# A change to a kernel

A Trainium2 kernel in raw Bass. Each change is traced through the code before it is run; then its result is given, and at the end why.

## The inputs

From the reference program:

~~~python
D_MODEL = 1024
BATCH = 1
SEQ = 1024
DEPTH = 1
CHUNK = 64
N_MIXERS = 3
N_HEADS = 16
HEAD_DIM = D_MODEL // N_HEADS
Q_BLOCK = 128
SG_CHUNK = 128
SG_WIDTH = D_MODEL
SG_GROUPS = 8
SG_GROUP_DIM = SG_WIDTH // SG_GROUPS
CONV_WIDTH = 31
D_FF = 4 * D_MODEL
N_A = (DEPTH + 2) // N_MIXERS
N_B = (DEPTH + 1) // N_MIXERS
N_C = DEPTH // N_MIXERS
EPS = 1e-6
D_MIX = D_MODEL
D_POOL = D_MIX // 4
POOL_WINDOWS = (2, 4, 8, 16)
N_POOL_GROUPS = len(POOL_WINDOWS)
POOL_GROUP = D_POOL // N_POOL_GROUPS
D_RWKV = D_MIX - D_POOL
HEAD_SIZE = 64
N_RWKV_HEADS = D_RWKV // HEAD_SIZE
D_DECAY_LORA = 64
D_AAA_LORA = 64
D_GATE_LORA = 128
D_RWKV_IN = 3 * D_RWKV + D_DECAY_LORA + D_AAA_LORA + D_GATE_LORA
D_IN = D_POOL + D_RWKV_IN
N_GROUPS = 4
EXPERTS_PER_GROUP = 8
N_EXPERTS = N_GROUPS * EXPERTS_PER_GROUP
TOP_K = 2
D_EXPERT = D_MODEL // 4
ROW_BLOCK = 128
LN_EPS = 1e-5
LNX_EPS = 64e-5
DEEPNORM_ALPHA = (2.0 * DEPTH) ** 0.25
DEEPNORM_BETA = (8.0 * DEPTH) ** -0.25
def setup_inputs(seed=0):
    out = dict(first_inputs(seed))
    for name, value in second_inputs(seed + 1).items():
        if name != "x":
            out[name + "_2"] = value
    return out
def setup_inputs(seed=0):
    import zlib
    import numpy as np
    out = dict(_drawn_inputs(seed))
    spreads = {}
    factors = {'norm_mix': 4.219,
     'fox_q_norm': 5.695,
     'fox_k_norm': 6.257,
     'a0_2': 4.622,
     'k_k_2': 23.644,
     'k_a_2': 3.193,
     'lnx_b_2': 28.92,
     'ln1_b_2': 3.768,
     'router_group_b_2': 4.998,
     'router_expert_b_2': 7.635,
     'ln2_b_2': 5.52,
     'w_up_2': 4.148,
     'lnx_g_2': 3.401}
    for name, (base, spread) in spreads.items():
        noise = np.random.default_rng([zlib.crc32(name.encode()), seed]).standard_normal(out[name].shape)
        drawn = base * np.exp(spread * noise) if base else spread * noise
        out[name] = __import__('jax').numpy.asarray(drawn.astype(out[name].dtype))
    for name, factor in factors.items():
        out[name] = (out[name] * factor).astype(out[name].dtype)
    return out
~~~

## The kernel

This version passes the check below. Parts that the changes do not touch are left out, as marked.

~~~python
from contextlib import ExitStack
import concourse.bass as bass
from concourse import mybir
F32 = mybir.dt.float32
BF16 = mybir.dt.bfloat16
I32 = mybir.dt.int32
U32 = mybir.dt.uint32
ALU = mybir.AluOpType
ACT = mybir.ActivationFunctionType
AX = mybir.AxisListType
P = 128
S = 1024
D = 1024
# ... lines 14 to 16 left out
HEADS = 16
# ... lines 18 to 30 left out
    def sb(self, name, shape, dt=F32):
        return self.stack.enter_context(self.nc.sbuf_tensor(f"{self.tag}_{name}", shape, dt))
    def ps(self, name, shape, dt=F32):
        return self.stack.enter_context(self.nc.psum_tensor(f"{self.tag}_{name}", shape, dt))
    def sem(self, name):
        handle = self.stack.enter_context(self.nc.semaphore(f"{self.tag}_{name}"))
        USED.append(handle)
        return handle
# ... lines 39 to 52 left out
def constants(nc, scope):
# ... lines 54 to 58 left out
    with Scope(nc, "cst") as c, nc.Block() as block:
        cleared = c.sem("cleared")
# ... lines 61 to 80 left out
        last = nc.tensor.matmul(pmod[:, m:m + 1], lhsT=acc[m // KT][:, (m % KT) * P:(m % KT + 1) * P],
                                rhs=ones[:, 0:1], start=True, stop=True)
# ... lines 83 to 86 left out
def first_columns_of_modulation(nc, dve, bank, cols, modc, finished):
    shift, scale = turned_rows(bank)
    bias, norm = KT, 7 * KT
# ... lines 90 to 97 left out
def modulation_columns(nc, dve, pmod, cols, n, modc, finished):
    bias, norm = KT + 3 * n * KT, KT + (6 + n) * KT
# ... lines 100 to 106 left out
def stage_norm_qkv(nc, x, cols1, w_ada, w_f, b_f, w_qkv, qk_gain, main, xres, modc, cols, silu, hT, wf, fb, ss, f_rows, gates, norm, gain, ident):
# ... lines 108 to 118 left out
    BLOCKS_OF = {"c11": (0, 0), "c22": (1, 1), "c21": (1, 0), "c12": (0, 1)}
    SQUARES = ("c11", "c22", "c21", "c12")
    with Scope(nc, "qkv") as s:
# ... lines 122 to 124 left out
        ps = s.ps("ps", [P, 8, NB])
# ... lines 126 to 167 left out
        with nc.Block() as block:
# ... lines 169 to 188 left out
            def _(pe):
                def product(c, i, name):
# ... lines 191 to 197 left out
                    t1, t2 = i * P, NB + i * P
# ... lines 199 to 214 left out
                def turn(r):
# ... lines 216 to 280 left out
            def _(act):
                def squares(c, i, name):
# ... lines 283 to 286 left out
                    t2, n2 = BLOCKS_OF[name]
# ... lines 288 to 329 left out
                for k in ON_ACT:
                    nc.scalar.activation(hT[:, k, :], hT[:, k, :], ACT.Identity, scale=modc[:, 0, 0, k:k + 1],
                                         bias=modc[:, 0, 1, k:k + 1]).then_inc(shifted_a, 1)
# ... lines 333 to 349 left out
            def _(dve):
# ... lines 351 to 370 left out
                def block_of(c, i, name):
                    t2, n2 = BLOCKS_OF[name]
# ... lines 373 to 377 left out
                def reduce_squares(c, i, name):
                    t2, n2 = BLOCKS_OF[name]
# ... lines 380 to 522 left out
        self.at = {}
    def add(self, *key):
        self.at[key] = len(self.at)
# ... lines 526 to 549 left out
def stage_attention(nc, x, xres, qkv, norm, gain, tail, f_rows, w_ada, w_o, silu, ada_acc, ident, ident16, future16):
    first = attention_turns()
    with Scope(nc, "att") as s:
# ... lines 553 to 560 left out
        wa = s.sb("wa", [P, 2, D])
        score = s.ps("score", [P, 4, NB])
        turn = s.ps("turn", [P, 2, NB])
# ... lines 564 to 578 left out
        with nc.Block() as block:
# ... lines 580 to 755 left out
            def _(act):
# ... lines 757 to 775 left out
                def exps(g, h):
# ... lines 777 to 779 left out
                    nc.scalar.activation(logits[g % 2][:, h, 0:(i + 1) * P], logits[g % 2][:, h, 0:(i + 1) * P], ACT.Exp,
                                         scale=-1.0, bias=nmax[:, g % 4, h, last:last + 1],
# ... lines 782 to 803 left out
            def _(pool):
                def stage(p):
                    for w in range(2):
                        heads = slice(w * HEADS + 2 * p, w * HEADS + 2 * p + 2)
# ... lines 808 to 825 left out
def finish_pass(nc, dve, C, gate, xres, t1, ended, base, copied):
# ... lines 827 to 832 left out
    def row(c, t, n, from_step):
        cs = slice(n * NB, (n + 1) * NB)
        dve.wait_ge(ended, from_step)
        scaled = step(nc.vector.tensor_tensor(c, c, gate[:, cs], ALU.mult))
# ... lines 837 to 866 left out
def stage_out_mlp(nc, main, tail, early, w1, w2, w_head, xres, ada_acc, b_ada, cols, modc, gates, ones, ident):
# ... lines 868 to 872 left out
    with Scope(nc, "mlp") as s:
# ... lines 874 to 878 left out
        ps = s.ps("ps", [P, 8, NB])
# ... lines 880 to 918 left out
        up, down, taken, part, squared = s.sem("up"), s.sem("down"), s.sem("taken"), s.sem("part"), s.sem("squared")
# ... lines 920 to 974 left out
        with nc.Block() as block:
# ... lines 976 to 1018 left out
            def _(pe):
# ... lines 1020 to 1024 left out
                def out_product(q, name):
# ... lines 1026 to 1028 left out
                    t1, t2 = 2 * q, 2 * q + 1
# ... lines 1030 to 1033 left out
                    rows, cols_of = {"m1": (main[:, t1, 0:NB], WO11), "m2": (main[:, t1, NB:D], WO21), "m5": (OS1, OT1),
# ... lines 1035 to 1102 left out
                def down_product(g, j, name):
                    t1, t2 = ((2 * (g % 2) + e) * P for e in range(2))
# ... lines 1105 to 1108 left out
                    T, S = down_sum[j % 2][0:3], down_sum[j % 2][3]
# ... lines 1110 to 1174 left out
            def _(act):
# ... lines 1176 to 1192 left out
                def take_h(half, c):
                    act.wait_ge(turned, half * KT + c + 1)
                    b = turn_bank(c) if half else 4 + c % 4
                    nc.scalar.activation(hT[:, c, half * NB:(half + 1) * NB], ps[:, b, :], ACT.Identity,
                                         scale=modc[:, 1, 0, c:c + 1], bias=modc[:, 1, 1, c:c + 1]).then_inc(h_taken, 1)
# ... lines 1198 to 1240 left out
            def _(dve):
                def sums_of(n):
                    A11, A12, A21, A22 = (w1s[:, n % 2, k0:k0 + HK, f * P:(f + 1) * P]
                                          for f, k0 in ((0, 0), (0, HK), (1, 0), (1, HK)))
                    S = [sums[n % 2][:, i, :].rearrange("p (k f) -> p k f", k=HK) for i in range(4)]
# ... lines 1246 to 1271 left out
                def add(n, name, out, product, other):
                    dve.wait_ge(up, up_at(n, product))
# ... lines 1274 to 1296 left out
                def down_sums(g, j, i, x):
                    at = FPAIRS * g + j
                    T, S = down_sum[j % 2][0:3], down_sum[j % 2][3]
# ... lines 1300 to 1309 left out
                    else:
                        dve.wait_ge(up, 7 * FPAIRS * (g // 2 + 1))
# ... lines 1312 to 1317 left out
                    else:
                        t1, t2 = ((2 * (g % 2) + e) * P for e in range(2))
# ... lines 1320 to 1450 left out
PAIRS = 6
HS = 64
NPAR = 10
MU_R, MU_K, MU_V, W0, A0, K_K, K_A, R_K, LNX_G, LNX_B = range(NPAR)
WIN = 64
WPAIRS = S // P // 2
LEVELS = 6
# ... lines 1458 to 1461 left out
class Steps:
    def __init__(self, sem, names):
        self.sem, self.names = sem, names.split()
    def at(self, i, name):
        return i * len(self.names) + self.names.index(name) + 1
class Early:
    def __init__(self, scope, par_all):
        self.par_all = par_all
        self.ws = scope.sb("ws", [P, 3, KT, P])
        self.up = scope.sb("up", [P, 3, P])
        self.gains = scope.sb("gains", [P, PAIRS * P])
        self.cst = scope.sb("cst", [P, 4 + LEVELS + 1, WIN])
        self.head_of = scope.sb("head_of", [P, 2])
        self.keep = scope.sb("keep", [P, 2 * P])
def stage_pool(nc, main, tail, early, head_cols, pool_w, inv_count, lora_in, gate, xres, y_dram, ident, pre, A):
# ... lines 1477 to 1479 left out
    with Scope(nc, "pool") as s:
# ... lines 1481 to 1484 left out
        ps = s.ps("ps", [P, 8, NB])
# ... lines 1486 to 1493 left out
        mm, copied, cleared, ended = s.sem("mm"), s.sem("copied"), s.sem("cleared"), s.sem("ended")
# ... lines 1495 to 1498 left out
        with nc.Block() as block:
            @block.sync
            def _(sp):
                sp.dma_start(hc[:], head_cols).then_inc(c_in, 16)
                sp.dma_start(pw[:], pool_w).then_inc(c_in, 16)
                sp.dma_start(ic[:], inv_count).then_inc(c_in, 16)
                sp.dma_start(pre.par_all[:], A["unit_cols"]).then_inc(pre_in, 16)
                sp.dma_start(pre.up[:], A["lora_up"][0]).then_inc(pre_in, 16)
# ... lines 1507 to 1509 left out
                sp.dma_start(pre.head_of[:], A["head_consts"]).then_inc(pre_in, 16)
# ... lines 1511 to 1553 left out
            def _(act):
                def take(half, n):
                    act.wait_ge(mm, place(half, n) + 1)
                    nc.scalar.copy(z[:, n, PAD + half * NB:PAD + (half + 1) * NB], ps[:, place(half, n), :]).then_inc(copied, 1)
                def scale_pooled(half, n):
                    i = 2 * half + POOLED.index(n)
                    act.wait_ge(pooled, i + 1)
                    nc.scalar.activation(mixed[:, n, half * NB:(half + 1) * NB], ps[:, i, :], ACT.Identity,
                                         scale=hc[:, 2 + n:3 + n]).then_inc(scaled, 1)
                for n in GROUP_ORDER:
                    take(0, n)
                for c in range(KT):
                    act.wait_ge(x_turned, c + 1)
                    nc.scalar.copy(xT[:, c, 0:NB], ps[:, 4 + c % 4, :]).then_inc(x_taken, 1)
# ... lines 1568 to 1570 left out
                nc.scalar.activation(lora_in[:, 1, :], lora_in[:, 1, :], ACT.Sigmoid).then_inc(bent, 1)
                act.wait_ge(lora, 4)
                nc.scalar.activation(lora_in[0:HS, 0, :], lora_in[0:HS, 0, :], ACT.Tanh).then_inc(bent, 1)
# ... lines 1574 to 1582 left out
            def _(dve):
# ... lines 1584 to 1618 left out
                nc.vector.memset(z[:, :, 0:PAD], 0.0).then_inc(cleared, 1)
                nc.vector.memset(acc[:, :, 0:PAD], 0.0).then_inc(cleared, 1)
                dve.wait_ge(ended, 15)
                dve.wait_ge(cleared, 2)
# ... lines 1623 to 1630 left out
def stage_rwkv(nc, ps, main, tail, early, pre, w_rkv, lora_up, ln_rows, lora_in, w_mix, ident):
    UT = 2 * P
    UNITS = PAIRS * WPAIRS
    NW = UT // WIN
    HALVES = P // WIN
    MID = WIN // 2 - 1
    TOP = LEVELS - 1
# ... lines 1638 to 1646 stand in the diff
        Z = s.sb("Z", [P, 3, UT + 1])
        rkv = s.sb("rkv", [P, 3, UT])
        R, K, V = (rkv[:, n, :] for n in range(3))
        T0, LW, L, LM, SA, AG, RK, KK, SQ, EP, EN, EX = (
            early[:, n * UT:(n + 1) * UT] for n in range(12))
        ends = s.sb("ends", [P, NW + 1])
# ... lines 1653 to 1659 stand in the diff
        KB = s.sb("KB", [P, 2, 2, P])
        tm = s.sb("tm", [P, 2, 3, P])
        GM = tail[:, 1536:2560].rearrange("p (h w n c) -> p h w n c", h=2, w=2, n=4)
        TI = tail[:, 0:256].rearrange("p (u c) -> p u c", u=4)
        TX = tail[:, 256:512].rearrange("p (u c) -> p u c", u=4)
# ... lines 1665 to 1675 left out
        mv = s.sb("mv", [P, 4, 2])
        rstd = s.sb("rstd", [P, 3, 4])
        def mixed(u):
            n = min(u, UNITS - 1)
            return mixT[:, 2 + n // WPAIRS, n % WPAIRS * UT:(n % WPAIRS + 1) * UT]
# ... lines 1681 to 1697 stand in the diff
        pe_y = Steps(s.sem("pe_norm"), "back")
        act_y = Steps(s.sem("act_norm"), "y_root n0 n1 n2 n3")
        dve_y = Steps(s.sem("dve_norm"), "s0 s1 s2 s3 a0 a1 a2 a3 y_eps y_inv y_nb y_out")
        pool_y = Steps(s.sem("pool_norm"), "y_g y_bv")
        pool_a = Steps(s.sem("pool_make"), "rk")
        def units():
            return [(2 * h + w, w, h) for h in range(2) for w in range(2)]
        def rows(e):
            return slice(e * WIN, (e + 1) * WIN)
        def heads(h):
            return slice(h * HS, (h + 1) * HS)
# ... lines 1709 to 1714 left out
        def wait(eng, steps, unit, name):
            if not (isinstance(unit, int) and unit < 0):
                eng.wait_ge(steps.sem, steps.at(unit, name))
        def each_unit(eng, body, around_last=None):
            for q in range(-1, UNITS + 1):
                last = q % WPAIRS == WPAIRS - 1
                nxt = q + 1 < UNITS
# ... lines 1722 to 1726 left out
        with nc.Block() as block:
            @block.sync
            def _(sp):
                for n in range(2):
                    sp.dma_start(main[:, :, D + n * NB:D + (n + 1) * NB], w_mix[n]).then_inc(mix_in, 16)
                for p in range(1, PAIRS):
                    for n in (1, 0, 2):
                        sp.wait_ge(pe_a.sem, pe_a.at((p - 1) * WPAIRS + WPAIRS - 1, "rkv"[n]))
                        sp.dma_start(ws[:, n, :, :], w_rkv[p][:, n, :, :]).then_inc(w_in[n], 16)
                        if n == 0:
                            sp.wait_ge(pe_a.sem, pe_a.at((p - 1) * WPAIRS + WPAIRS - 1, "g"))
                            sp.dma_start(up[:], lora_up[p]).then_inc(up_in, 16)
                sp.wait_ge(mix_in, 32)
                sp.wait_ge(pe_a.sem, pe_a.at(UNITS - 1, "g"))
                for n in range(2):
                    sp.dma_start(lora_in[:, n, :], ln_rows[n].partition_broadcast(P)).then_inc(rows_in, 16)
                sp.wait_ge(rows_in, 32)
            @block.tensor
            def _(pe):
                A_BANK, B_BANK = 6, 7
                def body(q, col, new_pair, prev, win, nxt):
# ... lines 1748 to 1760 stand in the diff
                        for k in range(KT):
                            last = nc.tensor.matmul(ps[:, B_BANK, 0:UT], lhsT=ws[:, 1, k, :], rhs=columns(k, slice(0, P)),
                                                    start=(k == 0), stop=(k == KT - 1))
                        last.then_inc(pe_a.sem, 1)
                    def project(n, halves):
# ... lines 1766 to 1768 left out
                        if 0 in halves:
                            if new_pair:
                                pe.wait_ge(w_in[n], 16 * new_pair)
                            if n == 0:
                                wait(pe, act_a, u, "a")
                            else:
                                wait(pe, act_a, u, "g")
                                if win:
# ... lines 1777 to 1782 stand in the diff
                        if 2 * KT - 1 in halves:
                            last.then_inc(pe_a.sem, 1)
                    def gram(w):
                        for n in range(2):
                            at = (2 * w + n) * 2 * WIN
                            for i, h, e in quarters(w):
                                last = nc.tensor.matmul(ps[rows(e), 2 + h, at:at + 2 * WIN].rearrange("p (a b) -> p a b", a=2),
                                                        lhsT=KB[heads(h), w, 1 - n, rows(e)],
                                                        rhs=AR[heads(h), u % 2, :, w * P + e * WIN:w * P + (e + 1) * WIN],
                                                        start=True, stop=True)
# ... lines 1793 to 1803 stand in the diff
                                                     V[:, w * P:(w + 1) * P])):
                                last = nc.tensor.transpose(ps[:, w, n * P:(n + 1) * P], src, ident[:])
# ... lines 1806 to 1813 stand in the diff
                        wait(pe, act_w, y, "y1")
                        nc.tensor.matmul(ps[:, B_BANK, UT:2 * UT], lhsT=up[:, 2, :], rhs=lora_in[:, 1, bass.ds(col, UT)],
                                         start=True, stop=True).then_inc(pe_a.sem, 1)
                        project_keys()
                    if win:
                        wait(pe, act_w, q, "b3")
                        wait(pe, dve_w, q, "gk")
                        for i, w, h, e, to in crossed():
# ... lines 1822 to 1838 stand in the diff
                            project(2, range(0, 1))
                        if l == 4:
                            project(2, range(4, 8))
                        if l == 5:
                            if prev:
                                if nxt:
                                    wait(pe, dve_a, u, "n2")
                                elif win:
                                    wait(pe, dve_w, q, "bon")
# ... lines 1848 to 1862 left out
                    for l in range(1, LEVELS):
                        if win:
                            wait(pe, dve_w, q, f"ti{l - 1}")
# ... lines 1866 to 1868 left out
                            last.then_inc(pe_w.sem, 1)
                        between(l)
                        if win:
                            wait(pe, act_w, q, f"x{l}")
                            if l == 1:
                                wait(pe, act_w, q, "tx_1")
                            else:
                                wait(pe, dve_w, q, f"tx{l - 1}")
                            if l == TOP and nxt:
                                wait(pe, dve_a, u, "r_z")
# ... lines 1879 to 1885 left out
                            last.then_inc(pe_w.sem, 1)
                        behind(l)
                    project(2, range(13, 16))
                    if not win:
                        if nxt:
                            wait(pe, dve_a, u, "R")
                            for w in range(2):
                                last = gram(w)
                            last.then_inc(pe_a.sem, 1)
                        return
                    wait(pe, dve_w, q, f"tx{TOP}")
                    wait(pe, act_w, q, "aw1")
                    if prev:
                        wait(pe, dve_y, y, "y_out")
                    elif nxt:
                        wait(pe, dve_a, u, "n2")
                    for tile in range(2):
# ... lines 1903 to 1906 left out
                        last.then_inc(pe_w.sem, 1)
# ... lines 1908 to 1929 left out
                    def e_state(n):
# ... lines 1931 to 1933 left out
                        last.then_inc(pe_w.sem, 1)
                    def y_state(n):
                        for h in range(2):
                            last = nc.tensor.matmul(y_out(h, n // HALVES, n % HALVES), lhsT=QT[heads(h), n, :], rhs=ST[heads(h), n, :],
                                                    start=False, stop=True)
                        return last
                    if nxt:
                        wait(pe, act_a, u, "v")
                    else:
                        wait(pe, act_w, y, "y1")
                    y_from_v(0)
                    wait(pe, act_w, q, "gh0")
                    e_from_v(0)
                    wait(pe, act_w, q, "gh1")
                    for w in range(2):
                        for i, h, e in quarters(w):
# ... lines 1950 to 1956 stand in the diff
                            last = nc.tensor.matmul(ps[heads(h), e, w * HS:(w + 1) * HS], lhsT=GH[rows(e), i, 0, :],
                                                    rhs=tm[rows(e), w, 0, heads(h)], start=True, stop=True)
                    last.then_inc(pe_w.sem, 1)
                    y_from_h(0)
                    e_from_h(0).then_inc(pe_w.sem, 1)
                    wait(pe, act_w, q, "z")
# ... lines 1963 to 1985 stand in the diff
                        gram(1).then_inc(pe_a.sem, 1)
# ... lines 1987 to 1993 stand in the diff
                        wait(pe, act_w, UNITS - 1, "y1")
                        wait(pe, dve_w, UNITS - 1, "st3")
                        wait(pe, dve_y, (PAIRS - 1) * WPAIRS, "y_out")
# ... lines 1997 to 2003 stand in the diff
            def _(act):
                def body(q, col, new_pair, prev, win, nxt):
                    u, y = q + 1, q - 1
                    def make(*args, **kw):
                        if nxt:
                            nc.scalar.activation(*args, **kw).then_inc(act_a.sem, 1)
                    def copy(steps, dst, src):
                        nc.scalar.copy(dst, src).then_inc(steps.sem, 1)
                    def bank(b):
                        return ps[:, b, 0:UT]
                    def x_out(l):
                        if win:
                            wait(act, pe_w, q, f"x{l}")
                            if l == 1:
# ... lines 2018 to 2027 stand in the diff
                        copy(act_w, AW[:, 0:2, 0, :], ps[:, 0:2, 0:HS])
                        for e in range(2):
                            copy(act_w, AW[rows(1 - e), 2:4, 0, :], ps[rows(e), 0:2, HS:P])
                        for w in range(2):
                            for h in range(2):
                                nc.scalar.activation(tm[:, w, 0, heads(h)], ps[:, w, P + h * HS:P + (h + 1) * HS], ACT.Identity,
                                                     scale=n2[:, w, h:h + 1]).then_inc(act_w.sem, 1)
                        wait(act, dve_w, q, "tx0")
                        for e in range(2):
                            copy(act_w, TX[rows(1 - e), 2:4, :], XS[rows(e), 2:4, :])
                    if nxt:
                        wait(act, pe_a, u, "k")
                        copy(act_a, Z[:, 1, 1:], bank(7))
                        copy(act_a, mixed(u), ps[:, 7, UT:2 * UT])
                    if win:
                        wait(act, pe_w, q, "ak_v")
# ... lines 2044 to 2046 left out
                    if nxt:
                        wait(act, dve_a, u, "kk")
# ... lines 2049 to 2059 left out
                    if nxt:
                        wait(act, pe_a, u, "r")
                        copy(act_a, Z[:, 0, 1:], bank(6))
                    if prev:
                        wait(act, dve_y, y, "y_nb")
                        for n in range(4):
                            nc.scalar.activation(YN[:, n // 2, n % 2, :], Y[:, n // 2, n % 2, :], ACT.Identity,
                                                 scale=rstd[:, 1, n:n + 1], bias=rstd[:, 2, n:n + 1]).then_inc(act_y.sem, 1)
                    x_out(4)
                    x_out(5)
                    if nxt:
                        wait(act, pe_a, u, "v")
                        copy(act_a, Z[:, 2, 1:], bank(7))
                    if win:
                        for w in range(2):
                            wait(act, pe_w, q, f"gh{w}")
                            copy(act_w, GH[:].rearrange("p (h w) a d -> p h w (a d)", w=2)[:, :, w, :],
                                 ps[:, 4 - 2 * w:6 - 2 * w, 0:P])
                        wait(act, pe_w, q, "z")
                        copy(act_w, ZT[:].rearrange("p (w e) d -> p w e d", e=HALVES),
                             ps[:, 0:HALVES, 0:2 * HS].rearrange("p e (w d) -> p w e d", w=2))
# ... lines 2081 to 2086 stand in the diff
                def body(q, col, new_pair, prev, win, nxt):
                    u, y = q + 1, q - 1
                    tt = nc.gpsimd.tensor_tensor
                    if prev:
                        gain = gains[:, (y // WPAIRS) * P:(y // WPAIRS + 1) * P].unsqueeze(1).to_broadcast([P, 2, P])
# ... lines 2092 to 2094 left out
                        wait(pool, pool_w, y, "bv")
# ... lines 2096 to 2098 left out
                    if win:
                        wait(pool, dve_w, q, "bon")
                        wait(pool, act_w, q, "b3")
                        tt(BV[:], tm[:, :, 2, :].rearrange("p w (h d) -> p w h d", h=2),
                           bon[:].unsqueeze(3).to_broadcast([P, 2, 2, HS]), ALU.mult).then_inc(pool_w.sem, 1)
                    if nxt:
                        wait(pool, dve_a, u, "r")
                        tt(RK[:], R, K, ALU.mult).then_inc(pool_a.sem, 1)
                each_unit(pool, body)
            @block.vector
            def _(dve):
                tt, ts, stt = nc.vector.tensor_tensor, nc.vector.tensor_scalar, nc.vector.scalar_tensor_tensor
                copy, rec, put = nc.vector.tensor_copy, nc.vector.reciprocal, nc.vector.copy_predicated
                block_of = [m.bitcast(U32).unsqueeze(1).unsqueeze(1).to_broadcast([P, 2, 2, WIN]) for m in level]
                def by_head(a):
                    return a[:].rearrange("p (h w) t -> p h w t", h=2)
                def windows(a):
# ... lines 2116 to 2123 stand in the diff
                        if nxt:
                            if need:
                                wait(dve, dve_a, u, need)
                            ins_of(*args, **kw).then_inc(dve_a.sem, 1)
                    def norm(need, ins_of, *args, **kw):
# ... lines 2129 to 2132 left out
                    def window(need, ins_of, *args, **kw):
                        if win:
                            if need:
                                wait(dve, dve_w, q, need)
                            ins_of(*args, **kw).then_inc(dve_w.sem, 1)
                    def get(steps, unit, name, exists):
                        if exists:
                            wait(dve, steps, unit, name)
                    def t_in(l):
                        if l < TOP:
                            get(pe_w, q, f"t{l}", win)
                            window(None, put, by_head(TI), block_of[l],
                                   ps[:, 2:4, 0:2 * WIN].rearrange("p h (w t) -> p h w t", w=2))
                            window(f"ti{l}", nc.vector.transpose, tail[:, 256:384], tail[:, 0:128])
                            for e in range(2):
                                window(None, nc.vector.transpose, tail[rows(1 - e), 384:512], tail[rows(e), 128:256])
                        else:
# ... lines 2150 to 2159 stand in the diff
                    for w in range(2):
                        for h in range(2):
                            window(None, stt, out=GM[:, h, w, 0:2, :].rearrange("p a b -> p (a b)"),
                                   in0=ps[:, 2 + h, 4 * w * WIN:(4 * w + 2) * WIN],
                                   scalar=n2[:, w, h:h + 1], in1=causal[:, 0:2 * WIN], op0=ALU.mult, op1=ALU.mult)
# ... lines 2165 to 2172 left out
                    window("tx0_0", nc.vector.transpose, tail[:, 0:128], tail[:, 256:384])
                    window("tx0", nc.vector.transpose, tail[:, 128:256], tail[:, 640:768])
                    get(act_w, y, "y1", prev)
                    for n in range(4):
                        norm(None, nc.vector.bn_stats, stats[:, n, :], Y[:, n // 2, n % 2, :])
# ... lines 2178 to 2186 stand in the diff
                    make("scan", tt, windows(LM), windows(L), windows(L)[:, :, MID:MID + 1].to_broadcast([P, NW, WIN]), ALU.subtract)
                    make("lm", tt, EX[:], LM[:], LW[:], ALU.subtract)
                    make("lm", copy, ends[:, 1:NW + 1], windows(LM)[:, :, WIN - 1])
                    make("ends", tt, fac_log[:], ends[:, 0:NW], windows(L)[:, :, MID], ALU.add)
                    make("fac", copy, ends[:, 0:1], ends[:, NW:NW + 1])
                    if new_pair is not None:
                        wait(dve, dve_a, u - 1, "carry")
                        nc.vector.memset(Z[:, :, 0:1], 0.0).then_inc(zeroed, 1)
# ... lines 2195 to 2210 stand in the diff
                    norm("y_inv", stt, out=rstd[:, 2, :], in0=mv[:, :, 0], scalar=-1.0, in1=rstd[:, 1, :], op0=ALU.mult, op1=ALU.mult)
                    t_in(3)
# ... lines 2213 to 2220 stand in the diff
                        wait(dve, act_a, y, "g")
                        wait(dve, pe_y, y, "back")
                        norm(None, stt, out=gate_then_out, in0=ps[:, 5, 0:UT], scalar=par_all[:, y * NPAR + LNX_B:y * NPAR + LNX_B + 1],
                             in1=gate_then_out, op0=ALU.add, op1=ALU.mult)
                    t_in(5)
# ... lines 2226 to 2229 left out
                    make("k_a", tt, KB[:, :, 0, :], K.rearrange("p (w t) -> p w t", w=2), tiles(EN), ALU.mult)
# ... lines 2231 to 2255 left out
                    else:
                        window("st2", ts, STF[:], ST[:, NW - 1, :], fac_exp[:, 0:1], None, ALU.mult)
                        get(pe_w, q, "e3", win)
                        window("stf3", stt, out=ST[:, 0, :], in0=ps[:, HALVES - 1, 0:HS], scalar=fac_exp[:, 0:1], in1=STF[:],
                               op0=ALU.mult, op1=ALU.add)
                    get(act_a, u, "fac", nxt)
# ... lines 2262 to 2268 stand in the diff
    for c in range(2):
        done(nc.vector.bn_stats(stats[:, c, :], src[:, c * NB:(c + 1) * NB]))
    done(nc.vector.bn_aggr(mv[:, 0:2], stats[:].rearrange("p a b -> p (a b)")))
    nc.vector.tensor_scalar(mv[:, 2:3], mv[:, 1:2], LN_EPS, None, ALU.add).then_inc(root_ready, 1)
    dve.wait_ge(rooted, n + 1)
# ... lines 2274 to 2303 left out
def stage_mix_route(nc, ps, mixT, ws, rows, hres, h_dram, w_router, b_router, counts_in, tok_of_row, routing, w_gu, w_d, gu, dn,
# ... lines 2305 to 2309 left out
    with Scope(nc, "mixr") as s:
# ... lines 2311 to 2335 left out
        with nc.Block() as block:
# ... lines 2337 to 2350 left out
            def _(pe):
# ... lines 2352 to 2356 left out
                def turn(t):
# ... lines 2358 to 2437 left out
            def _(dve):
                step = [0]
                tt, ts, stt, red, ttr = (nc.vector.tensor_tensor, nc.vector.tensor_scalar, nc.vector.scalar_tensor_tensor,
# ... lines 2441 to 2478 left out
                def find_slot(t):
# ... lines 2480 to 2493 left out
                    for c in range(2):
                        ts(slot[:, c, t % 2, :], iota_p, pos[:, c, t:t + 1], None, ALU.is_equal).then_inc(slotted_half, 1)
# ... lines 2496 to 2519 left out
def stage_experts_combine(nc, h_dram, w_gu, w_d, gu, dn, xg, over, tok_of_row, routing, y_dram, room, rows, diag, hres, dest, wgt, ln_rows,
                          out_rows, ident):
    NW = 4
    RING = 4
    with Scope(nc, "ex") as s:
# ... lines 2525 to 2540 left out
        ps = s.ps("ps", [P, 2 * RING, NB])
        px, pg, ph, py = (ps[:, 2 * n:2 * n + 2, :] for n in range(4))
# ... lines 2543 to 2564 left out
        with nc.Block() as block:
            @block.sync
            def _(sp):
# ... lines 2568 to 2574 left out
                for n in range(2):
                    sp.dma_start(rows[:, n, :], ln_rows[n].partition_broadcast(P)).then_inc(r_in, 16)
# ... lines 2577 to 2654 left out
            def _(pe):
# ... lines 2656 to 2660 left out
                def up(ring, b, n):
# ... lines 2662 to 2808 left out
            def _(dve):
# ... lines 2810 to 2841 left out
                tt, ts, red, stt = (nc.vector.tensor_tensor, nc.vector.tensor_scalar, nc.vector.tensor_reduce,
# ... lines 2843 to 2941 left out
def first_program(nc, A, scope, xres, f_rows, consts):
# ... lines 2943 to 2956 left out
    tail = scope.sb("tail", [P, 7 * NB])
# ... lines 2958 to 2968 left out
            ps = x.ps("ps", [P, 8, NB])
# ... lines 2970 to 2988 left out
def layouts_second(np, I):
# ... lines 2990 to 3000 left out
    pool_w = np.zeros((P, 2, P), np.float32)
# ... lines 3002 to 3005 left out
    up = np.zeros((PAIRS, P, 3, P), np.float32)
# ... lines 3007 to 3020 left out
    heads = (a[:, None] // 64 == np.arange(2)[None, :]).astype(np.float32)
# ... lines 3022 to 3055 left out
def kernel(**inputs):
# ... lines 3057 to 3059 left out
    I = {k: np.asarray(v) for k, v in inputs.items()}
    L = {**layouts_first(np, I), **layouts_second(np, I), **layouts_third(np, I)}
    nc = _bacc.Bacc("TRN2", target_bir_lowering=False, num_devices=1)
    arrays, A = {}, {}
    for name, a in L.items():
        a = np.ascontiguousarray(a)
        arrays[f"in_{name}"] = a
        A[name] = nc.dram_tensor(f"in_{name}", a.shape, mybir.dt.from_np(a.dtype), kind="ExternalInput").ap()
    out = nc.dram_tensor("out_0", (1, S, D), F32, kind="ExternalOutput").ap()
    h_rows = nc.dram_tensor("h_rows", (S, D), F32, kind="Internal").ap()
    f_rows = nc.dram_tensor("f_rows", (HEADS, S), F32, kind="Internal").ap()
    y_rows = nc.dram_tensor("y_rows", (ROWS, D), F32, kind="Internal").ap()
    USED.clear()
    with Scope(nc, "all") as g:
        consts = constants(nc, g)
        xres = g.sb("xres", [P, TT, D])
        main, tail, early, gates, norm = first_program(nc, A, g, xres, f_rows, consts)
# ... lines 3077 to 3080 left out
~~~

## The check

Each version is built for the chip and then run in the instruction-level simulator with its race detector on. The run must end, and the outputs must be finite and agree with the reference within bounds. A version can fail by a data race, a semaphore race, a deadlock, NaN or inf, wrong values, a read of memory that it has not written, or a refusal by the build. The simulator fills memory that was never written with NaN and refuses most reads of bytes that still belong to an earlier tile.

## Change 1, to the kernel above

~~~diff
--- before.py
+++ after.py
@@ -1638,9 +1638,9 @@
     with Scope(nc, "rwkv") as s:
         ws, up, par_all, gains, cst, head_of, keep = pre.ws, pre.up, pre.par_all, pre.gains, pre.cst, pre.head_of, pre.keep
         xT, mixT = main[:, :, 2 * D:3 * D], main[:, :, 0:D]
-        par = s.sb("par", [P, NPAR])
-        half = s.sb("half", [P, 4])
-        one_ka = s.sb("one_ka", [P, 1])
+        halves = tail[:, 768:768 + UNITS * NPAR]
+        rest_ka = tail[:, 1024:1024 + UNITS * NPAR]
+        rk_all = tail[:, 1280:1280 + 2 * UNITS].rearrange("p (u h) -> p u h", h=2)
         causal = cst[:, 0:4, :].rearrange("p a b -> p (a b)")
         level = [cst[:, 4 + n, :] for n in range(LEVELS)]
         same_place = cst[:, 4 + LEVELS, :]
@@ -1653,7 +1653,6 @@
         fac_log = s.sb("fac_log", [P, NW])
         fac_exp = s.sb("fac_exp", [P, NW])
         fac_in = s.sb("fac_in", [P, NW - 1])
-        rk_of = s.sb("rk_of", [P, 2])
         n2 = s.sb("n2", [P, 2, 2])
         bon = s.sb("bon", [P, 2, 2])
         AR = early[:, 12 * UT:16 * UT].rearrange("p (a b c) -> p a b c", a=2, b=2)
@@ -1681,17 +1680,17 @@
         w_in = [s.sem("w_in_r"), s.sem("w_in_k"), s.sem("w_in_v")]
         mixed_first, rows_in = s.sem("mixed_first"), s.sem("rows_in")
         up_in, cleared, zeroed, mix_in = s.sem("up_in"), s.sem("cleared"), s.sem("zeroed"), s.sem("mix_in")
-        pe_l = Steps(s.sem("pe_lora"), "w a")
+        pe_l = Steps(s.sem("pe_lora"), "wa")
         pe_a = Steps(s.sem("pe_make"), "g k kk_sum r v gram")
         act_a = Steps(s.sem("act_make"), "w a k g kk_sq ep en ex fac r v")
-        dve_a = Steps(s.sem("dve_make"), "par half one_ka lw scan lm lx ends fac ends_on k_d k kk ag k_a rk_of sq_max n2 "
+        dve_a = Steps(s.sem("dve_make"), "lw scan lm lx ends fac ends_on k_d k kk ag k_a sq_max n2 "
                       "r_z r_d r sakk A B K v_z v_d v R carry fac_in")
-        pe_w = Steps(s.sem("pe_win"), "bonus turn ak_v " +
-                     " ".join(f"x{l} t{l}" for l in range(1, TOP)) + f" x{TOP} u{TOP} gh0 gh1 q z own0 "
+        pe_w = Steps(s.sem("pe_win"), "turn ak_v x1 t1 x2 bonus t2 " +
+                     " ".join(f"x{l} t{l}" for l in range(3, TOP)) + f" x{TOP} u{TOP} gh0 gh1 q z own0 "
                      "e0 own1 e1 y_half e2 own2 e3 y")
         act_w = Steps(s.sem("act_win"), "tmkv aw0 aw0_0 aw0_1 b0 b1 b2 b3 tx_0 tx_1 aw1 " + " ".join(f"x{l}" for l in range(1, LEVELS)) +
                       " gh0 gh1 z y0 y1")
-        dve_w = Steps(s.sem("dve_win"), "gb0 gb1 gb2 gb3 ab0 ab1 tx0_0 tx0 gk ti0_0 ti0 bon ti1 tx1_0 tx1_1 tx1 ti2 tx2_0 tx2_1 tx2 "
+        dve_w = Steps(s.sem("dve_win"), "gb0 gb1 gb2 gb3 ab0 ab1 tx0_0 tx0 gk ti0_0 ti0 ti1 tx1_0 tx1_1 tx1 ti2 tx2_0 tx2_1 tx2 bon "
                       "ti3 tx3_0 tx3_1 tx3 ti4 tx4_0 tx4_1 tx4 tx5 "
                       "stf0 q st0 stf1 st1 stf2 st2 stf3 st3")
         pool_w = Steps(s.sem("pool_win"), "bv")
@@ -1748,13 +1747,15 @@
                     u, y = q + 1, q - 1
                     def columns(k, part):
                         return xT[part, k, (col + NB) % S:(col + NB) % S + UT]
-                    def decay_and_rate(unit, n):
+                    def decay_and_rate(unit):
                         if unit >= UNITS:
                             return
                         if unit and unit % WPAIRS == 0:
                             pe.wait_ge(up_in, 16 * (unit // WPAIRS))
-                        nc.tensor.matmul(ps[:, 4, n * UT:(n + 1) * UT], lhsT=up[:, n, :],
-                                         rhs=lora_in[:, 0, bass.ds(unit % WPAIRS * UT, UT)], start=True, stop=True).then_inc(pe_l.sem, 1)
+                        for n in range(2):
+                            last = nc.tensor.matmul(ps[:, 4 + n, 0:UT], lhsT=up[heads(n), n, :],
+                                                    rhs=lora_in[heads(n), 0, bass.ds(unit % WPAIRS * UT, UT)], start=True, stop=True)
+                        last.then_inc(pe_l.sem, 1)
                     def project_keys():
                         if new_pair:
                             pe.wait_ge(w_in[1], 16 * new_pair)
@@ -1777,6 +1778,8 @@
                                     wait(pe, act_w, q, "aw1")
                         for at in halves:
                             k, half = at // 2, at % 2
+                            if n and at == 1:
+                                wait(pe, dve_a, u, "n2")
                             for m in range(2):
                                 last = nc.tensor.matmul(ps[heads(m), banks[half], 0:UT], lhsT=ws[heads(half), n, k, heads(m)],
                                                         rhs=columns(k, heads(half)), start=(k == 0), stop=(k == KT - 1))
@@ -1793,11 +1796,6 @@
                         return last
                     if win:
                         wait(pe, dve_a, q, "R")
-                        wait(pe, pool_a, q, "rk")
-                        for w in range(2):
-                            last = nc.tensor.matmul(ps[:, 5, 2 * w:2 * w + 2], lhsT=RK[:, w * P:(w + 1) * P], rhs=rk_of[:],
-                                                    start=True, stop=True)
-                        last.then_inc(pe_w.sem, 1)
                         wait(pe, dve_w, y, "st3")
                         for w in range(2):
                             for n, src in enumerate((AR[:, q % 2, 0, w * P:(w + 1) * P], KB[:, w, 1, :], KB[:, w, 0, :],
@@ -1806,8 +1804,7 @@
                         last.then_inc(pe_w.sem, 1)
                     if nxt:
                         if u < 2:
-                            for n in range(2):
-                                decay_and_rate(u, n)
+                            decay_and_rate(u)
                         if new_pair:
                             pe.wait_ge(up_in, 16 * new_pair)
                         wait(pe, act_a, u - 1, "v")
@@ -1822,17 +1819,25 @@
                             last = nc.tensor.matmul(ps[rows(to), h, w * HS:(w + 1) * HS], lhsT=GM[rows(e), h, w, 2, :],
                                                     rhs=tm[rows(e), w, 2, heads(h)], start=True, stop=True)
                         last.then_inc(pe_w.sem, 1)
+                    def sums_by_head(at, rows_of, factor):
+                        for w in range(2):
+                            for h in range(2):
+                                for e in range(HALVES):
+                                    last = nc.tensor.matmul(ps[rows(e), h, at + w:at + w + 1],
+                                                            lhsT=rows_of[heads(h), w * P + e * WIN:w * P + (e + 1) * WIN],
+                                                            rhs=factor[heads(h), h:h + 1], start=True, stop=True)
+                        return last
                     def between(l):
                         if l == 1:
                             project(0, range(0, 4))
                         if l == 2:
+                            if win:
+                                wait(pe, act_w, q, "aw1")
+                                wait(pe, pool_a, q, "rk")
+                                sums_by_head(0, RK, rk_all[:, q, :]).then_inc(pe_w.sem, 1)
                             if nxt:
                                 wait(pe, act_a, u, "kk_sq")
-                                wait(pe, dve_w, q, "bon")
-                                for w in range(2):
-                                    last = nc.tensor.matmul(ps[:, 5, 2 * w:2 * w + 2], lhsT=SQ[:, w * P:(w + 1) * P], rhs=head_of[:],
-                                                            start=True, stop=True)
-                                last.then_inc(pe_a.sem, 1)
+                                sums_by_head(2, SQ, head_of).then_inc(pe_a.sem, 1)
                             project(0, range(7, 10))
                         if l == 3:
                             project(0, range(13, 16))
@@ -1950,7 +1955,9 @@
                             last = nc.tensor.matmul(ps[heads(h), 2 + e, w * WIN:(w + 1) * WIN], lhsT=GH[rows(e), i, 0, :],
                                                     rhs=GM[rows(e), h, w, 1, :], start=True, stop=True)
                     last.then_inc(pe_w.sem, 1)
+                    wait(pe, dve_w, q, "bon")
                     if nxt:
+                        wait(pe, dve_a, u, "n2")
                         wait(pe, dve_a, u, "v_z")
                     for w in range(2):
                         for i, h, e in quarters(w):
@@ -1963,23 +1970,23 @@
                     wait(pe, dve_w, y, "st3")
                     wait(pe, pe_w, q, "own0")
                     e_state(0)
-                    wait(pe, dve_w, q, "q")
-                    y_state(0)
                     e_from_v(1)
                     e_from_h(1).then_inc(pe_w.sem, 1)
                     wait(pe, dve_w, q, "st0")
                     e_state(1)
+                    wait(pe, dve_w, q, "q")
+                    y_state(0)
                     y_state(1).then_inc(pe_w.sem, 1)
-                    decay_and_rate(u + 1, 0)
+                    if nxt:
+                        wait(pe, dve_a, u, "R")
+                        gram(0)
                     wait(pe, dve_w, q, "st1")
                     wait(pe, pe_w, q, "own1")
                     e_state(2)
                     wait(pe, act_w, q, "y0")
                     y_from_v(1)
                     y_from_h(1).then_inc(pe_w.sem, 1)
-                    if nxt:
-                        wait(pe, dve_a, u, "R")
-                        gram(0)
+                    decay_and_rate(u + 1)
                     wait(pe, dve_w, q, "st2")
                     e_state(3)
                     if nxt:
@@ -1987,7 +1994,6 @@
                     wait(pe, pe_w, q, "own2")
                     y_state(2)
                     y_state(3).then_inc(pe_w.sem, 1)
-                    decay_and_rate(u + 1, 1)
                 def mix_first(n):
                     if n == 0:
                         pe.wait_ge(mix_in, 32)
@@ -1997,7 +2003,7 @@
                     for k in range(KT):
                         nc.tensor.matmul(ps[:, n, :], lhsT=mixT[:, k, 0:P], rhs=main[:, k, D + n * NB:D + (n + 1) * NB],
                                          start=(k == 0), stop=(k == KT - 1)).then_inc(mixed_first, 1)
-                pe.wait_ge(cleared, 2)
+                pe.wait_ge(cleared, 5)
                 each_unit(pe, body, mix_first)
                 pe.wait_ge(mixed_first, 2 * KT)
             @block.scalar
@@ -2018,10 +2024,10 @@
                                 wait(act, act_w, q, "tx_1")
                             copy(act_w, XS[:].rearrange("p (h w) t -> p h (w t)", h=2), ps[:, 2:4, 0:2 * WIN])
                     if nxt:
-                        wait(act, dve_a, u, "one_ka")
-                        wait(act, pe_l, u, "a")
-                        make(LW[:], ps[:, 4, 0:UT], ACT.Tanh, bias=half[:, 0:1], scale=0.5)
-                        make(SA[:], ps[:, 4, UT:2 * UT], ACT.Tanh, bias=half[:, 1:2], scale=0.5)
+                        wait(act, dve_a, u - 1, "fac_in")
+                        wait(act, pe_l, u, "wa")
+                        make(LW[:], ps[:, 4, 0:UT], ACT.Tanh, bias=halves[:, u * NPAR + W0:u * NPAR + W0 + 1], scale=0.5)
+                        make(SA[:], ps[:, 5, 0:UT], ACT.Tanh, bias=halves[:, u * NPAR + A0:u * NPAR + A0 + 1], scale=0.5)
                     if win:
                         wait(act, pe_w, q, "turn")
                         copy(act_w, tm[:, :, 1:3, :], ps[:, 0:2, 2 * P:4 * P].rearrange("p w (a b) -> p w a b", a=2))
@@ -2081,6 +2087,7 @@
                         for w in range(2):
                             wait(act, pe_w, q, ("y_half", "y")[w])
                             copy(act_w, Y[:, w, :, :], ps[:, 6:8, 0:HS])
+                act.wait_ge(cleared, 5)
                 each_unit(act, body)
             @block.gpsimd
             def _(pool):
@@ -2116,8 +2123,6 @@
                     return a[:].rearrange("p (n t) -> p n t", n=NW)
                 def tiles(a):
                     return a[:].rearrange("p (w t) -> p w t", w=2)
-                def col_of(n):
-                    return par[:, n:n + 1]
                 def body(q, col, new_pair, prev, win, nxt):
                     u, y = q + 1, q - 1
                     def make(need, ins_of, *args, **kw):
@@ -2150,10 +2155,9 @@
                             get(pe_w, q, f"u{l}", win)
                             window(f"tx{l - 1}", put, by_head(TX), block_of[l],
                                    ps[:, 4, 0:4 * WIN].rearrange("p (h w t) -> p h w t", h=2, w=2))
-                    get(dve_a, u - 1, "fac_in", nxt)
-                    make(None, copy, par[:], par_all[:, u * NPAR:(u + 1) * NPAR] if nxt else None)
-                    make("par", ts, half[:], par[:, W0:K_A + 1], 0.5, None, ALU.mult)
-                    make("par", ts, one_ka[:], col_of(K_A), -0.5, 1.0, ALU.mult, ALU.add)
+                    def col_of(n, table=par_all):
+                        at = min(u, UNITS - 1) * NPAR + n
+                        return table[:, at:at + 1]
                     get(pe_a, q, "gram", win)
                     if win:
                         wait(dve, dve_a, q, "n2")
@@ -2178,9 +2182,6 @@
                     for n in range(4):
                         norm("s3" if n == 0 else None, nc.vector.bn_aggr, mv[:, n, :], stats[:, n, :])
                     norm("a3", ts, rstd[:, 0, :], mv[:, :, 1], LNX_EPS, None, ALU.add)
-                    get(pe_w, q, "bonus", win)
-                    get(pool_w, y, "bv", win and prev)
-                    window(None, copy, bon[:].rearrange("p w h -> p (w h)"), ps[:, 5, 0:4])
                     get(act_a, u, "a", nxt)
                     make(None, ts, LW[:], LW[:], 0.5 * DECAY, 0.5 * DECAY, ALU.mult, ALU.add)
                     make("lw", nc.vector.tensor_tensor_scan, L[:], keep[:], LW[:], 0.0, ALU.mult, ALU.add)
@@ -2195,16 +2196,19 @@
                         dve.wait_ge(zeroed, new_pair + 1)
                     get(act_a, u, "k", nxt)
                     make(None, tt, T0[:], Z[:, 1, 0:UT], Z[:, 1, 1:], ALU.subtract)
+                    get(pool_a, q, "rk", win and nxt)
                     make("k_d", stt, out=K, in0=T0[:], scalar=col_of(MU_K), in1=Z[:, 1, 1:], op0=ALU.mult, op1=ALU.add)
                     make("k", ts, KK[:], K, col_of(K_K), None, ALU.mult)
                     t_in(1)
-                    make("one_ka", ts, AG[:], SA[:], half[:, 3:4], one_ka[:], ALU.mult, ALU.add)
+                    make(None, ts, AG[:], SA[:], col_of(K_A, halves), col_of(K_A, rest_ka), ALU.mult, ALU.add)
                     make("ag", tt, K, K, AG[:], ALU.mult)
-                    make("par", ts, rk_of[:], head_of[:], col_of(R_K), None, ALU.mult)
                     t_in(2)
+                    get(pe_w, q, "bonus", win)
+                    get(pool_w, y, "bv", win and prev)
+                    window(None, copy, bon[:].rearrange("p w h -> p h w"), ps[:, 0:2, 0:2])
                     get(pe_a, u, "kk_sum", nxt)
                     get(act_w, q, "b3", win and nxt)
-                    make(None, ts, n2[:].rearrange("p w h -> p (w h)"), ps[:, 5, 0:4], 2.0, 2e-24, ALU.mult, ALU.max)
+                    make(None, ts, n2[:].rearrange("p w h -> p h w"), ps[:, 0:2, 2:4], 2.0, 2e-24, ALU.mult, ALU.max)
                     make("sq_max", rec, n2[:].rearrange("p w h -> p (w h)"), n2[:].rearrange("p w h -> p (w h)"))
                     get(act_y, y, "y_root", prev)
                     norm(None, rec, rstd[:, 1, :], rstd[:, 1, :])
@@ -2213,8 +2217,8 @@
                     get(act_a, u, "r", nxt)
                     make(None, tt, Z[:, 0, 1:], ps[:, 4, 0:UT], Z[:, 0, 1:], ALU.add)
                     make("r_z", tt, T0[:], Z[:, 0, 0:UT], Z[:, 0, 1:], ALU.subtract)
+                    t_in(4)
                     make("r_d", stt, out=R, in0=T0[:], scalar=col_of(MU_R), in1=Z[:, 0, 1:], op0=ALU.mult, op1=ALU.add)
-                    t_in(4)
                     make("ag", stt, out=SA[:], in0=SA[:], scalar=1.0, in1=KK[:], op0=ALU.add, op1=ALU.mult)
                     if prev:
                         gate_then_out = mixed(y)
@@ -2262,7 +2266,12 @@
                     make(None, copy, fac_in[:], fac_exp[:, 1:NW])
                 nc.vector.memset(ends[:], 0.0).then_inc(cleared, 1)
                 nc.vector.memset(ST[:], 0.0).then_inc(cleared, 1)
-                dve.wait_ge(cleared, 2)
+                ts(halves, par_all[:], 0.5, None, ALU.mult).then_inc(cleared, 1)
+                ts(rest_ka, par_all[:], -0.5, 1.0, ALU.mult, ALU.add).then_inc(cleared, 1)
+                tt(rk_all, head_of[:].unsqueeze(1).to_broadcast([P, UNITS, 2]),
+                   par_all[:].rearrange("p (u n) -> p u n", n=NPAR)[:, :, R_K:R_K + 1].to_broadcast([P, UNITS, 2]),
+                   ALU.mult).then_inc(cleared, 1)
+                dve.wait_ge(cleared, 5)
                 each_unit(dve, body)
                 dve.wait_ge(dve_y.sem, dve_y.at(UNITS - 1, "y_out"))
 def layer_norm_steps(nc, dve, src, stats, mv, g_row, b_row, n, done, root_ready, rooted):
~~~

### Trace

1. The hunks in order.
 - The per-unit `par`, `half`, `one_ka` go, and tables in `tail` come: `halves` 768:1008, `rest_ka` 1024:1264, `rk_all` 1280:1328 (UNITS = 6*4 = 24, NPAR = 10).
 - `rk_of` goes.
 - The step lists change: `wa` is one step, four `dve_a` names go, `bonus` and `bon` move later.
 - `decay_and_rate` writes banks 4 and 5 with 64-row contractions.
 - `project` waits for `n2` at `at == 1`.
 - The early bonus product goes. `sums_by_head` now writes banks 0 and 1, columns 0:2 (bonus) and 2:4 (kk).
 - Waits on `bon` and `n2` come before z.
 - In the state tail, `y_state(0)` is later, `gram(0)` and its `R` wait are earlier, and the decay products are merged.
 - `cleared` counts to 5 on PE, ACT and DVE.
 - DVE reads `bon` and `n2` from banks 0:2, waits for `rk` before K, and does `t_in(4)` before `r`.

2. Do the tables overlap anything in `tail`?
 - TI is 0:256 and TX 256:512. The transposes read up to 768. GM is 1536:2560, and `tail` has 3584 columns.
 - The three tables lie in 768:1328 and are disjoint from each other and from every printed view.
 - Lines 1665 to 1675, which place other windows, are left out, so nothing more can be said there.

3. Who writes the tables?
 - Three DVE instructions each increment `cleared`, after the two memsets: 5 in all.
 - PE, ACT and DVE wait for 5 before `each_unit`. Pool reads none of the tables.
 - `halves` at W0 and A0 equals the old `half[:, 0]` and `half[:, 1]`. K_A gives 0.5*ka and 1 - 0.5*ka, as before.
 - `rk_all` is head_of times R_K, shape [128, 24, 2], and both inputs broadcast to that shape.
 - At u = 24, `col_of` is clamped by `min(u, UNITS - 1)`.

4. Step counts, DVE make.
 - LW→lw, scan, lm, lx, ends, fac, ends_on, T0→k_d, k, kk, AG→ag, K→k_a, sq_max, n2, Z→r_z, T0→r_d, R→r, SA→sakk. Every name meets its instruction.
 - For `dve_w`, `bon` is issued after t_in(2) and before t_in(3), which is its place in the list.
 - For `pe_w`, turn, ak_v, x1, t1, x2, then bonus inside `between(2)`, then t2: equal.
 - The tail gives own0, e0, own1, e1, y_half, e2, own2, e3, y: equal.
 - `pe_l` has one increment per unit, so unit 0 gives 1, unit 1 gives 2, and unit 2 (at the end of q=0) gives 3.

5. Are the new products right?
 - `up[heads(n), n, :]` against `lora_in[heads(n), 0, ...]`: Tanh bends rows 0:64 only, so decay lives there and rate in 64:128. If the dropped halves of `up` are zero, the sums are the same; the layout lines that fill it are left out.
 - The two row tiles write banks 4 and 5, different banks, which respects the row-tile rule of the Trainium skill's PSUM page.
 - In `sums_by_head`, head h is the row tile and also picks bank h, so row tiles never share a bank. Token w*128+e*64+t lands on partition e*64+t, column at+w.
 - DVE reads (h, w) into the view "p w h -> p h w", which matches.
 - Each start clears bits only. Open r groups sit in other banks (r is read from 6 and 4).

6. Is there a bank conflict between the `bon` read (banks 0, 1) and the kk product into the same banks?
 - `between(2)` lost its `wait(pe, dve_w, q, "bon")`, so the bonus increment alone could release DVE while kk sums are being written.
 - DVE, however, runs `t_in(2)` first, and that does `get(pe_w, q, "t2")`. PE issues t2 after `between(2)`, hence after the kk product, and the Trainium skill's tensor engine page says matmuls complete in program order.
 - The DVE read therefore starts after both sums have ended. The order of `t_in(2)` ahead of `bon` closes it.

7. Writes before the sums and after the reads.
 - ACT's reads of banks 0:2 end with aw1, and PE waits for `aw1`.
 - The next writer of banks 0 or 1 could be `project(2, ...)`, whose second bank is unseen. It waits for `n2` at `at == 1`, and n2 follows bon on DVE.
 - `e_from_v(1)` comes after the `tx5` wait, and tx5 follows both bon and n2 in DVE order.
 - z waits for bon and n2 by name. At q=-1 only the kk product runs, and the next turn waits for `R`.

8. Can `between(2)` deadlock?
 - kk_sq needs dve kk, which precedes t_in(1), and that needs only t1.
 - rk(q) is made by Pool in body q-1, after bon(q-1) and r(u) of that body. None of these wait on body q.
 - n2 needs t2, kk_sum and b3. The first `project(2, ...)` call is range(0, 1), which misses `at == 1`; the call with 1 is in left-out lines.

9. K and R against Pool's RK.
 - The early bonus used to prove RK(q) read. The new `get(pool_a, q, "rk", win and nxt)` stands before K and so before R.
 - Pool overwrites RK(u) only after bon(q), which follows the bonus read of RK.

10. Banks 4 and 5 for decay(u+1).
 - Earlier readers include gh0 (ACT, waited), r_z (waited at TOP), y_out (waited before the tile loop), and tx5, st0 and st1 (waited).
 - Next body: r waits act "a", and back waits n2, which follows DVE's own wait for act "a". SA in bank 5 is read by then.
 - Body 0 issues decay(1) at its start, after `R` of unit 0, which follows r_z.
 - LW and SA may be overwritten once `fac_in` of u-1 is in, which is the last `dve_a` step. At u=0 the helper skips.
 - `up` reload waits for g of the pair's last unit, whose decay product is earlier on PE.

11. `gram(0)` moved forward.
 - It writes banks 2 and 3. Their readers gh1 and q are waited for, q now before y_state(0).
 - The `R` wait now precedes e2. It would hang only if DVE put R behind its wait for e2. Lines 2231 to 2255 are left out. R follows v_z, v_d and v in the list, and v_z must precede z, so an early place is likely.
 - The later `y_state(0)` still precedes y_half and st3's rewrite of ST[0].
 - `t_in(4)` before `r`: t4 on PE has no printed wait for r or r_d, and r_z is issued before it.

12. Weighing: no printed line yields a fault. The riskiest new access is the DVE read of `bon` beside the kk sums, closed by `get(pe_w, q, "t2")` in `t_in(2)`. What remains open is unseen `tail` placement and R's place among the state steps. The forecast is a pass.

Verdict before the run: it passes the check (chance of passing: 80 in 100).

### Result

The version failed with a data race.

~~~text
RaceCondition: Single-core race (core 0)
WRITE(rwkv_tm) without proper synchronization with prior op READ(rwkv_tm) which is Pool instruction #50, but this WRITE is only synchronized with Pool instructions through #49.
Prior Instruction I-22738 :  PL TensorTensor wait:S[rwkv_act_win]>=8 out=[dt.float32@rwkv_BV_set:[[256, 128], [1, 256]]] in=[dt.float32@rwkv_tm_set+256:[[768, 128], [384, 2], [1, 128]], dt.float32@rwkv_bon_set:[[4, 128], [1, 4], [0, 64]]] op=AluOpType.mult  update:S[rwkv_pool_win]++1
Current Instruction I-21390 : ACT TensorCopy wait:S[rwkv_pe_win]>=27 out=[dt.float32@rwkv_tm_set+128:[[768, 128], [384, 2], [1, 256]]] in=[dt.float32@mixing_ps_set+256:[[4096, 128], [512, 2], [1, 256]]]  update:S[rwkv_act_win]++1
~~~

## Trying a fix

The prior line is Pool's `BV` product reading `tm[:, :, 2, :]`: act_win 8 is `b3` of unit 0. The current line is ACT's copy into `tm[:, :, 1:3, :]`: with 26 names in `pe_w`, pe_win 27 is `turn` of unit 1. Nothing puts Pool #50 before that copy. PE formerly waited for `rk` of q before `turn`, and Pool makes that `rk` after `bv` of q-1, so `turn` proved the read done. The change moved the `rk` wait and bonus product into `between(2)`, behind `turn`. ACT therefore needs `bv` of q-1 before its copy; waiting there covers exactly the overwriting instruction and leaves the bonus late. DVE's rewrites of `bon` and K already have waits for `bv` and `rk`; no other printed write shows this slip.

~~~diff
--- before.py
+++ after.py
@@ -2030,4 +2030,5 @@
                         make(SA[:], ps[:, 5, 0:UT], ACT.Tanh, bias=halves[:, u * NPAR + A0:u * NPAR + A0 + 1], scale=0.5)
                     if win:
+                        wait(act, pool_w, y, "bv")
                         wait(act, pe_w, q, "turn")
                         copy(act_w, tm[:, :, 1:3, :], ps[:, 0:2, 2 * P:4 * P].rearrange("p w (a b) -> p w a b", a=2))
~~~

ACT now waits for a count of q on `pool_w`, so Pool's read of `tm` ends before the copy. The helper skips y = -1. The awaited `bv` needs only `bon` and `b3` of the previous unit, so no cycle appears, and the next `bv` increment follows ACT's own later `b3`. No step count changes. The risk left is a second fault in `R` before e2, the moved banks or the unseen `tail` views. Chance of passing: 82 in 100.

The patched version passed the check.

The run confirms that the one added wait orders Pool's read before ACT's copy; the patched version was not run on a chip. It cures the fault. ACT's queue is in order, so the copy and the ACT work behind it now stand until Pool's `BV` product of the previous unit has ended. `wait(pe, pool_a, q, "rk")` before `turn` would also do, but would hold PE. The forecast's "needs only `bon` and `b3`" is too narrow: that product also stands behind Pool's earlier instructions, some of whose waits are left out.

## Why change 1 failed

The rule comes from the Trainium skill's architecture overview: engines run independently, and unsynchronised access to the same memory is a real hazard. Before the change, ACT had its order from PE, which waited for Pool before `turn`. A chip has no order here either, so V could be overwritten in `tm` before Pool reads it (not run).

The trace in hindsight. Step 9 stopped short. It said "The early bonus used to prove RK(q) read" and followed the removed `wait(pe, pool_a, q, "rk")` only to RK, K and R. The wait also covered every earlier Pool instruction.

No step visited ACT's `copy(act_w, tm[:, :, 1:3, :], ...)`. Step 8 even placed rk(q) "in body q-1, after bon(q-1)", which is just behind BV(q-1) in the printed Pool body. Listing the Pool instructions ahead of `rk` and asking who overwrites their inputs between `turn` and `between(2)` would have exposed it. The printed DVE wait `get(pool_w, y, "bv", win and prev)` cannot hold back ACT's copy.

Step 12's "no printed line yields a fault" is therefore false. The counts of step 4 and the `t2` order of step 6 hold.

To carry over. When a wait is moved later or removed, list every earlier instruction on the awaited in-order engine. For each buffer those instructions read, find the next writer; for each buffer they write, find the next reader or writer. Look on the waiting engine and on any engine that had inherited the order through its increments, and check that some other wait still orders each access.
